# Two-layer network of gated delta-rule and differential-attention branches with adaptive modulation

A Trainium2 kernel in Tile, and a series of changes to it. Each change is traced through the code, then its result is given.

For each of two layers the kernel projects tokens with matmuls on operands split into `F32R` high and low parts, inverts triangular blocks in `invert`, runs a chunked recurrence in `scan`, and computes attention over 1024 prompt and 32 sample tokens. Intermediate tensors pass through DRAM scratch such as `s.oascr`, `s.zscr` and `s.grec`. During `scan` and attention, `pad` draws projection matmuls from the generator `s.fill`, and for layer 0 `fillers` also mixes in pieces of the modulation from `mods`. `manual_schedule` keeps the PE instructions of that part in code order, while the work of the other engines is ordered by tile dependencies and by the slots of the tagged pools.

## The inputs

The reference program's inputs, by name, type and shape:

~~~text
x_prompt: float32 [1, 1024, 1024]
x_sample: float32 [1, 32, 1024]
c_prompt: float32 [1, 1024]
c_sample: float32 [1, 1024]
cache_k: float32 [2, 1, 8, 128, 128]
cache_v: float32 [2, 1, 8, 128, 128]
state_ssm: float32 [2, 1, 8, 128, 128]
state_conv: float32 [2, 1, 3, 3072]
norm_w: float32 [2, 1024]
w_ada: float32 [2, 1024, 3072]
b_ada: float32 [2, 3072]
w_in: float32 [2, 1024, 10256]
conv_w: float32 [2, 4, 3072]
a_log: float32 [2, 8]
dt_bias: float32 [2, 8]
gdn_norm_w: float32 [2, 128]
lam_qk: float32 [2, 4, 64]
diff_norm_w: float32 [2, 128]
w_proj_a: float32 [2, 1024, 1024]
w_proj_b: float32 [2, 1024, 1024]
w_out: float32 [2, 1024, 1024]
final_norm_w: float32 [1024]
~~~

## The kernel

This version passes the check below. Parts that the changes do not touch are left out, as marked.

~~~python
import math
from contextlib import ExitStack
import numpy as np
import concourse.bacc as bacc
import concourse.bass as bass
import concourse.tile as tile
from concourse import mybir
F32 = mybir.dt.float32
F32R = mybir.dt.float32r
AF = mybir.ActivationFunctionType
OP = mybir.AluOpType
AX = mybir.AxisListType.X
PSUM = bass.MemoryType.PSUM
DRAM = bass.MemoryType.DRAM
L = 2
D = 1024
TP = 1024
TS = 32
T = TP + TS
NC = 9
H = 8
PAST = 128
D_QK = 64
EPS = 1e-6
NEG = -1.0e30
GROUPS = ((0, 384), (384, 384), (768, 288))
KT = D // 128
C_UA, C_ZA, C_BA, C_QB, C_KB, C_VB, C_ZB, C_GA, C_GB = 0, 3072, 4096, 4112, 5136, 6160, 7184, 8208, 9232
def csize(c):
    return 128 if c < 8 else TS
class Net:
    P_MOD = 2.8e3
    CUT = 24
    P_INV, P_MERGE, P_SCAN = 44e3, 3e3, 200.0
    P_HEAD, P_SOFT, P_KEY, P_LATE = 10e3, 500., 200., 600.0
    def __init__(s, tc, io):
        s.tc, s.nc, s.io = tc, tc.nc, io
        s.wq = s.nc.sync
        s.ld = s.nc.sync
        s.st = s.nc.sync
    def tt(s, out, a, b, op, eng=None):
        (eng or s.nc.vector).tensor_tensor(out, a, b, op=op)
    def ts(s, out, a, s1, s2=None, op0=OP.mult, op1=OP.add, eng=None):
        if s2 is None:
            (eng or s.nc.vector).tensor_scalar(out, a, s1, None, op0=op0)
        else:
            (eng or s.nc.vector).tensor_scalar(out, a, s1, s2, op0=op0, op1=op1)
    def stt(s, out, a, sc, b, op0, op1):
        s.nc.vector.scalar_tensor_tensor(out, a, sc, b, op0=op0, op1=op1)
    def act(s, out, a, func, **kw):
        s.nc.scalar.activation(out, a, func, **kw)
    def cp(s, out, a):
        s.nc.scalar.copy(out, a)
    def mm(s, out, lhsT, rhs, start=True, stop=True):
        s.nc.tensor.matmul(out, lhsT, rhs, start=start, stop=stop)
    def tr(s, out, a):
        n = a.shape[0]
        s.nc.tensor.transpose(out, a, s.ident[0:n, 0:n])
    def setup(s, st):
        tc, nc = s.tc, s.nc
        P = lambda name, bufs=1, **kw: st.enter_context(tc.tile_pool(name=name, bufs=bufs, **kw))
# ... lines 62 to 67 left out
        s.ident = c.tile([128, 128], F32, name="ident")
        s.tri = c.tile([128, 128], F32, name="tri")
        s.maskb = c.tile([128, 128], F32, name="maskb")
        s.ones = c.tile([128, 128], F32, name="ones")
        s.mhalf = c.tile([128, 72], F32, name="mhalf")
# ... lines 73 to 77 left out
        s.x1 = d.tile([T, D], F32, name="x1")
        s.x1h = d.tile([T, 512], F32, name="x1h")
        s.grow = [d.tile([NC, H, 128], F32, name=f"grow{l}") for l in range(L)]
        s.grec = [d.tile([H, NC, 128, 6, 128], F32, name=f"grec{l}") for l in range(L)]
        s.ublk = [d.tile([128, 64, 64], F32, name=f"ublk{l}") for l in range(L)]
        s.u12 = [d.tile([H, 64, 8, 64], F32, name=f"u12{l}") for l in range(L)]
        s.xblk = [d.tile([128, 64, 64], F32, name=f"xblk{l}") for l in range(L)]
        s.pblk = [d.tile([128, 64, 64], F32, name=f"pblk{l}") for l in range(L)]
        s.ublks = [d.tile([H, 32, 32], F32, name=f"ublks{l}") for l in range(L)]
        s.pblks = [d.tile([H, 32, 32], F32, name=f"pblks{l}") for l in range(L)]
        s.qscr = [d.tile([2, 16, 32, T], F32, name=f"qscr{l}") for l in range(L)]
        s.kscr = [d.tile([2, 16, 32, T], F32, name=f"kscr{l}") for l in range(L)]
        s.vscr = [d.tile([T, D], F32, name=f"vscr{l}") for l in range(L)]
        s.zscr = [[d.tile([8, 128, T], F32, name=f"z{l}_{i}") for i in range(4)] for l in range(L)]
        s.oascr = [d.tile([H, 128, T], F32, name=f"oa{l}") for l in range(L)]
        s.obscr = [d.tile([H, 128, T], F32, name=f"ob{l}") for l in range(L)]
        s.rrow = [d.tile([H, NC, 128], F32, name=f"rrow{l}") for l in range(L)]
        s.mscr = [d.tile([8, 128, T], F32, name=f"m{l}") for l in range(L)]
        s.grd = [d.tile([16, 128], F32, name=f"gate{l}") for l in range(L)]
    def vectors(s, tmp):
        nc, io, c = s.nc, s.io, s.cpool
        v = tmp.tile([84, 128], F32, name="vrows")
        s.ld.dma_start(out=v[0:16], in_=io["norm_w"].rearrange("l (k p) -> (l k) p", p=128))
        s.ld.dma_start(out=v[16:64], in_=io["b_ada"].rearrange("l (k p) -> (l k) p", p=128))
        s.ld.dma_start(out=v[64:72], in_=io["c_prompt"].rearrange("b (k p) -> (b k) p", p=128))
        s.ld.dma_start(out=v[72:80], in_=io["c_sample"].rearrange("b (k p) -> (b k) p", p=128))
        s.ld.dma_start(out=v[80:82], in_=io["gdn_norm_w"])
        s.ld.dma_start(out=v[82:84], in_=io["diff_norm_w"])
        ps = s.pt.tile([128, 512], F32, tag="pt", name="psv")
        s.tr(ps[:, 0:84], v)
        s.vec = c.tile([128, 84], F32, name="vec")
        s.cp(s.vec, ps[:, 0:84])
        s.convT = c.tile([128, L, 96], F32, name="convT")
        s.halo = c.tile([128, L, 72], F32, name="halo")
        for l in range(L):
            a = tmp.tile([96, 128], F32, name="crow")
            s.ld.dma_start(out=a, in_=io["conv_w"][l].rearrange("j (t p) -> (j t) p", p=128))
            b = tmp.tile([72, 128], F32, name="hrow")
            s.ld.dma_start(out=b, in_=io["state_conv"][l, 0].rearrange("j (t p) -> (j t) p", p=128))
            ps = s.pt.tile([128, 512], F32, tag="pt", name="psv")
            s.tr(ps[:, 0:96], a)
            s.tr(ps[:, 128:200], b)
            s.cp(s.convT[:, l], ps[:, 0:96])
            s.cp(s.halo[:, l], ps[:, 128:200])
        s.gnw = c.tile([128, L], F32, name="gnw")
        s.dnw = c.tile([128, L], F32, name="dnw")
        s.ts(s.gnw, s.vec[:, 80:82], 0.5)
        for l in range(L):
            li = 0.8 - 0.6 * math.exp(-0.3 * l)
            s.ts(s.dnw[:, l:l + 1], s.vec[:, 82 + l:83 + l], 0.5 * (1.0 - li))
        s.md, s.mA = [None] * L, [None] * L
    def wload(s, src, k0, nk, c0, n, pool=None, eng=None, own_raw=True):
        wp = pool or s.wp
        raw = (wp if own_raw else s.wp).tile([128, 1024], F32, tag="wraw", name="wraw")
        s.wq.dma_start(
            out=raw.rearrange("p (k f) -> p k f", k=nk),
            in_=src[k0 * 128:(k0 + nk) * 128, c0:c0 + n].rearrange("(k p) f -> p k f", p=128),
        )
        hi = wp.tile([128, 1024], F32R, tag="whi", name="whi")
        lo = wp.tile([128, 1024], F32R, tag="wlo", name="wlo")
        s.cp(hi, raw)
        s.tt(lo, raw, hi.bitcast(F32), OP.subtract, eng=eng)
        hi, lo = (x.rearrange("p (k f) -> p k f", k=nk) for x in (hi, lo))
        return [(hi[:, k], lo[:, k]) for k in range(nk)]
    def group(s, w, act, g):
        n = GROUPS[g][1]
        ps = s.pd.tile([128, 512], F32, tag="pd", name="pd")
        yield from s.steps(ps[:, :n], [(w[k][a], act[b][g][:, k, :n]) for k in range(KT) for a, b in ((0, 0), (0, 1), (1, 0))])
        return ps
    def steps(s, out, pairs):
        for i, (a, b) in enumerate(pairs):
            s.mm(out, a, b, start=i == 0, stop=i == len(pairs) - 1)
            yield b.shape[-1] / 2.4
    @staticmethod
    def now(gen):
        while True:
            try:
                next(gen)
            except StopIteration as e:
                return e.value
    def pad(s, ns):
        while ns > 0:
            d = next(s.fill, None)
            if d is None:
                return
            ns -= d
    def accumulate(s, out, pairs):
        s.accumulate2(out, pairs, True, True)
    def accumulate2(s, out, pairs, first, last):
        for i, (a, b) in enumerate(pairs):
            s.mm(out, a, b, start=first and i == 0, stop=last and i == len(pairs) - 1)
    def mod_init(s, l, pool):
        nc, c = s.nc, s.cpool
        s.mp = pool
        s.cst = pool.tile([128, KT, 128], F32R, name="cst")
# ... lines 173 to 177 left out
        s.md[l] = c.tile([128, 24, 2], F32, name=f"md{l}")
        s.mA[l] = c.tile([128, 2, KT], F32, name=f"mA{l}")
    def mod_chunk(s, l, part, c, wpool=None, eng=None, own_raw=True):
        w = s.io["w_ada"][l]
        c0 = part * 1024 + c * 256
        pm = s.pm.tile([128, 512], F32, tag=s.pm_tag, name="pm")
        for kk in range(2):
            x = s.wload(w, kk * 4, 4, c0, 256, pool=wpool, eng=eng, own_raw=own_raw)
            s.accumulate2(pm[:, 0:256], [(s.cst[:, kk * 4 + k, :], x[k][i]) for k in range(4) for i in range(2)], kk == 0, kk == 1)
            if kk == 0:
                yield 853.0
        row = s.mp.tile([4, 256], F32, tag="mrow", name="mrow")
        s.cp(row, pm[0:4, 0:256])
        yield 853.0
        for j in range(2):
            s.tr(pm[:, 256 + j * 4:260 + j * 4], row[:, j * 128:(j + 1) * 128])
        m4 = s.mp.tile([128, 2, 4], F32, tag="m4", name="m4")
        s.cp(m4, pm[:, 256:264].rearrange("p (c f) -> p c f", f=4))
        cb = c0 // 128
        md = s.md[l][:, cb:cb + 2]
        s.tt(md, m4[:, :, 0:2], m4[:, :, 2:4], OP.add)
        b = s.vec[:, 16 + 24 * l + cb:18 + 24 * l + cb]
        s.tt(md, md, b.unsqueeze(2).to_broadcast([128, 2, 2]), OP.add)
        if part == 1:
            for j in range(2):
                s.stt(s.mA[l][:, j, 2 * c:2 * c + 2], s.md[l][:, cb:cb + 2, j], 1.0, s.vec[:, 8 * l + 2 * c:8 * l + 2 * c + 2], OP.add, OP.mult)
    def mod_gate(s, l):
        gt = s.mp.tile([128, 2, 8], F32, tag="gt", name="gt")
        for j in range(2):
            s.ts(gt[:, j], s.md[l][:, 16:24, j], 0.5)
        ps = s.pm.tile([128, 512], F32, tag=s.pm_tag, name="psm")
        s.tr(ps[0:16, 0:128], gt.rearrange("p a b -> p (a b)"))
        gr = s.mp.tile([16, 128], F32, tag="gr", name="gr")
        s.cp(gr, ps[0:16, 0:128])
        s.st.dma_start(out=s.grd[l], in_=gr)
    def start(s, h, pool, wpool, xpool):
# ... lines 214 to 216 left out
        xT = pool.tile([128, KT, T], F32, name="xT")
        def tok(t):
            n = csize(t)
            x = xpool.tile([128, D], F32, tag="x", name="x")
            s.ld.dma_start(out=x[:n], in_=io["x_prompt"][0, t * 128:t * 128 + 128] if t < 8 else io["x_sample"][0])
            r = s.norm_stats(xpool, x, n)
            xn = xpool.tile([128, D], F32, tag="xn", name="xn")
            s.ts(xn[0:n], x[0:n], r[0:n])
            ps = s.pb.tile([128, 1024], F32, tag="pb", name="pst")
# ... lines 226 to 228 left out
        def apply(k, g):
            t0, n = GROUPS[g]
            f = s.ev.tile([128, 384], F32, tag="ev", name="hf")
# ... lines 232 to 253 left out
    def rstd(s, pool, ss, n, scale, add):
        r = pool.tile([128, n], F32, tag=f"rs{n}", name="rs")
# ... lines 256 to 261 left out
    def norm_stats(s, pool, x, n):
        junk = pool.tile([128, D], F32, tag="xn", name="junk")
        ss = pool.tile([128, 1], F32, tag="ss", name="ss")
        s.act(junk[0:n], x[0:n], AF.Square, accum_out=ss[0:n])
        r = pool.tile([128, 1], F32, tag="rs1", name="rs1")
# ... lines 267 to 269 left out
    def norm_tile(s, pool, l, x, t, h):
# ... lines 271 to 274 left out
        xn = pool.tile([128, D], F32, tag="xn", name="xn")
        s.ts(xn[0:n], x[0:n], r[0:n])
        ps = s.pb.tile([128, 1024], F32, tag="pb", name="pst")
        hf = pool.tile([128, KT, 128], F32, tag="hf", name="hf")
# ... lines 279 to 287 left out
    def act_tiles(s, pool, nm):
        return [[pool.tile([128, KT, n], F32R, name=f"{nm}{a}{g}") for g, (_, n) in enumerate(GROUPS)] for a in range(2)]
    def gates(s, l, pool, h):
        nc, io = s.nc, s.io
        raw = pool.tile([128, KT, 16], F32, name="baw")
        s.ld.dma_start(out=raw, in_=io["w_in"][l][:, C_BA:C_BA + 16].rearrange("(k p) f -> p k f", p=128))
        w = s.tmp4.tile([128, 1024], F32R, tag="eg", name="bas").rearrange("p (k f) -> p k f", k=KT)
# ... lines 295 to 298 left out
        for g, (o, n) in enumerate(GROUPS):
            ps = s.pd.tile([128, 512], F32, tag="pd", name="pba")
            s.accumulate(ps[:, :n], [(w[:, k, :], h[i][g][:, k, :n]) for k in range(KT) for i in range(2)])
            ba.append(s.ev.tile([128, 384], F32, tag="ev", name="ba"))
# ... lines 303 to 305 left out
        pt = s.pt.tile([128, 512], F32, tag="pt", name="ptb")
# ... lines 307 to 311 left out
        tk = pool.tile([128, NC, 16], F32, name="tk")
        lo = pool.tile([128, NC, 16], F32, name="tklo")
# ... lines 314 to 318 left out
        e = pool.tile([128, NC, H], F32, name="gb_e")
# ... lines 320 to 322 left out
        s.beta = s.gp.tile([128, NC, H], F32, name="beta")
        nc.vector.reciprocal(s.beta, e)
        al = pool.tile([128, 2, H], F32, name="al")
        s.ld.dma_start(out=al[:, 0], in_=io["a_log"][l].partition_broadcast(128))
        s.ld.dma_start(out=al[:, 1], in_=io["dt_bias"][l].partition_broadcast(128))
        nea = pool.tile([128, H], F32, name="nea")
        s.act(nea, al[:, 0], AF.Exp)
        s.ts(nea, nea, -1.0)
        y = pool.tile([128, NC, H], F32, name="gy")
        s.tt(y, tk[:, :, 8:16], al[:, 1:2].to_broadcast([128, NC, H]), OP.add)
        u = pool.tile([128, NC, H], F32, name="gu")
        s.act(u, y, AF.Abs)
        s.act(u, u, AF.Exp, scale=-1.0)
        d = pool.tile([128, NC, H], F32, name="gd")
# ... lines 337 to 339 left out
        z = pool.tile([128, NC, H], F32, name="gz")
# ... lines 341 to 349 left out
        pg = s.pt.tile([128, 512], F32, tag="pt", name="ptg")
# ... lines 351 to 354 left out
        G = pool.tile([128, 72], F32, name="G")
# ... lines 356 to 358 left out
        gl = pool.tile([128, 72], F32, name="Gl")
        s.cp(gl, pg[:, 128:200])
        s.nG = s.gp.tile([128, NC, H], F32, name="nG")
        s.neG = s.gp.tile([128, NC, H], F32, name="neG")
        s.kde = s.gp.tile([128, NC, H], F32, name="kde")
        s.egl = s.gp.tile([128, NC, H], F32, name="egl")
# ... lines 365 to 371 left out
        pr = s.pt.tile([128, 512], F32, tag="pt", name="ptr")
        s.tr(pr[0:72, 0:128], G)
        gr = pool.tile([72, 128], F32, name="gr")
        s.cp(gr, pr[0:72, 0:128])
        s.st.dma_start(out=s.grow[l].rearrange("c h t -> (c h) t"), in_=gr)
    def conv_load(s, l, pool, ti):
        w = s.wload(s.io["w_in"][l], 0, KT, C_UA + ti * 128, 128)
        u = pool.tile([128, 1062], F32, tag="u", name="u")
# ... lines 380 to 390 left out
    def conv_silu(s, l, pool, u, ti, tag, cv):
# ... lines 392 to 394 left out
        acc = pool.tile([128, 1059], F32, tag="acc", name="acc")
# ... lines 396 to 399 left out
        th = pool.tile([128, 1059], F32, tag="th", name="th")
        s.act(th, acc, AF.Tanh, scale=0.5)
        q = pool.tile([128, 1059], F32, tag=tag, name=tag)
# ... lines 403 to 429 left out
    def cc(t, c):
        return t[:, c * 128:c * 128 + 128] if c < 8 else t[:, 1027:1059]
    def gdn1(s, l, pool, h, hd, cv, gates=None):
        nc = s.nc
        q, k, v = s.conv_head(l, pool, h, hd, cv, gates)
        Gb = pool.tile([128, NC, 128], F32, tag="Gb", name="Gb")
        s.ld.dma_start(out=Gb, in_=s.grow[l][:, hd, :].partition_broadcast(128))
        kt = pool.tile([128, NC, 128], F32, tag="kt", name="kt")
        vt = pool.tile([128, NC, 128], F32, tag="vt", name="vt")
        sq = pool.tile([128, 2, NC], F32, tag="sq", name="sq")
        nc.vector.memset(sq, 0.0)
        junk = pool.tile([128, 128], F32, tag="junkA", name="junkA")
        for c0, cn in ((0, 4), (4, 4), (8, 1)):
            n = csize(c0)
            for src, dst in ((k, kt), (v, vt), (q, None)):
                pt = s.pt.tile([128, 512], F32, tag="pt", name="ptt")
# ... lines 446 to 456 left out
        sk = pool.tile([128, NC], F32, tag="sk", name="sk")
        r = pool.tile([128, NC], F32, tag="r", name="r")
        ir = pool.tile([128, NC], F32, tag="ir", name="ir")
        rc = pool.tile([128, NC], F32, tag="rc", name="rc")
        ks = pool.tile([128, NC], F32, tag="ks", name="ks")
# ... lines 462 to 469 left out
        eg = pool.tile([128, NC, 128], F32, tag="eg", name="eg")
        s.act(eg, Gb, AF.Exp)
        qd = pool.tile([128, T], F32, tag="qd", name="qd")
# ... lines 473 to 480 left out
        U = pool.tile([128, 8, 128], F32, tag="U", name="U")
        for c in range(NC):
            n = csize(c)
            ps = s.pt.tile([128, 512], F32, tag="pt", name="ptk")
# ... lines 485 to 487 left out
            E = pool.tile([128, 128], F32, tag="E", name="E")
            s.act(E[:n, :n], Gb[:n, c, :n], AF.Exp, bias=s.nG[:n, c, hd:hd + 1])
            o = pool.tile([128, 3, 128], F32, tag="rec", name="rec")
# ... lines 491 to 496 left out
            else:
                us = pool.tile([TS, TS], F32, tag="us", name="us")
# ... lines 499 to 509 left out
    def conv_out(s, l, pool, cv):
        pt = s.pt.tile([128, 512], F32, tag="pt", name="ptc")
        o = pool.tile([72, 2, 128], F32, name="cvo")
# ... lines 513 to 517 left out
    def invert(s, l, pool):
        nc = s.nc
        for B, nb, src, xd, pdst in ((64, 128, s.ublk[l], s.xblk[l], s.pblk[l]), (32, H, s.ublks[l], None, s.pblks[l])):
            ub, X = (pool.tile([128, 4096], F32, tag=nm, name=nm)[:nb, 0:B * B].rearrange("p (a b) -> p a b", b=B) for nm in ("ub", "X"))
            s.ld.dma_start(out=ub, in_=src)
            tmp = [pool.tile([128, n], F32, tag=f"itmp{k}", name=f"itmp{k}") for k, n in enumerate((1024, 600))]
            Xf = X.rearrange("p a b -> p (a b)")
            nc.vector.memset(Xf, 0.0)
            nc.vector.memset(Xf[:, 0:B * B:B + 1], 1.0)
            for j in range(B - 1):
                m, w = B - 1 - j, j + 1
                for c0, c1, eng, k in ((0, min(w, s.CUT), nc.vector, 0), (s.CUT, w, nc.gpsimd, 1)):
                    if B == 64 and c1 > c0 or B < 64 and k == 0:
                        c1 = c1 if B == 64 else w
                        t = tmp[k][0:nb, 0:m * (c1 - c0)].rearrange("p (a b) -> p a b", b=c1 - c0)
                        s.tt(t, ub[:, j, j + 1:B].unsqueeze(2).to_broadcast([nb, m, c1 - c0]),
                             X[:, j:j + 1, c0:c1].to_broadcast([nb, m, c1 - c0]), OP.mult, eng=eng)
                        s.tt(X[:, j + 1:B, c0:c1], X[:, j + 1:B, c0:c1], t, OP.subtract, eng=eng)
                if j % 8 == 7:
                    yield
            nc.vector.tensor_copy(ub.rearrange("p a b -> p b a"), X)
            s.st.dma_start(out=pdst, in_=ub)
            if xd is not None:
                s.st.dma_start(out=xd, in_=X)
            yield
    def merge_inverse(s, l, pool, hd):
        nc = s.nc
        xy = pool.tile([128, 8, 64], F32, tag="mxy", name="mxy")
        x1, y = xy[0:64], xy
        u = pool.tile([64, 8, 64], F32, tag="mu", name="mu")
        Pm = pool.tile([128, 8, 128], F32, tag="mP", name="mP")
# ... lines 549 to 555 left out
        pt = s.pa.tile([128, 512], F32, tag="pa", name="ptm")
# ... lines 557 to 560 left out
        pt = s.pa.tile([128, 512], F32, tag="pa", name="ptm")
# ... lines 562 to 566 left out
    def scan(s, l, pool, gap):
        nc, io = s.nc, s.io
        S = [pool.tile([128, 128], F32, name=f"S{hd}") for hd in range(H)]
        Ss = [pool.tile([128, 128], F32, name=f"Ss{hd}") for hd in range(H)]
# ... lines 571 to 574 left out
        def first(c, hd):
            n, st = csize(c), (S if c < 8 else Ss)[hd]
            if hd == 0:
                out[c] = (pool.tile([128, H, 128], F32, tag="ob", name="ob"), pool.tile([128, H], F32, tag="osq", name="osq"))
            rec = pool.tile([128, 6, 128], F32, tag="srec", name="srec")
            src = s.grec[l][hd]
            if c < 8:
                s.ld.dma_start(out=rec, in_=src[c])
            else:
                s.ld.dma_start(out=rec[0:n, 0:2], in_=src[c, 0:n, 0:2])
                s.ld.dma_start(out=rec[0:n, 2, 0:n], in_=src[c, 0:n, 2, 0:n])
                s.ld.dma_start(out=rec[:, 3:5, 0:n], in_=src[c, :, 3:5, 0:n])
                s.ld.dma_start(out=rec[0:n, 5, 0:n], in_=src[c, 0:n, 5, 0:n])
            ps = s.pa.tile([128, 512], F32, tag="pa", name="pts")
            s.mm(ps[:n, 0:128], rec[:, 3, :n], st)
            R = pool.tile([128, 128], F32, tag="R", name="R")
            s.stt(R[:n], ps[:n, 0:128], s.neG[:n, c, hd:hd + 1], rec[:n, 1], OP.mult, OP.add)
            return c, hd, n, st, rec, ps, R
        def second(x):
            c, hd, n, st, rec, ps, R = x
            s.mm(ps[:n, 128:256], rec[:n, 5, :n], R[:n])
            w = pool.tile([128, 128], F32, tag="w", name="w")
            s.act(w[:n], ps[:n, 128:256], AF.Copy, scale=s.cw[:n, c, hd:hd + 1])
            return x + (w,)
        def third(x):
            c, hd, n, st, rec, ps, R, w = x
            s.mm(ps[:, 256:384], rec[:n, 0], w[:n])
            po = s.pb.tile([128, 512], F32, tag="pb", name="po")
            s.mm(po[:n, 0:128], rec[:, 4, :n], st, stop=False)
            s.mm(po[:n, 0:128], rec[:n, 2, :n], w[:n], start=False)
            s.stt(st, st, s.egl[:, c, hd:hd + 1], ps[:, 256:384], OP.mult, OP.add)
            ob, sq = out[c]
            s.cp(ob[:n, hd], po[:n, 0:128])
            junk = pool.tile([128, 128], F32, tag="junkD", name="junkD")
            s.act(junk[:n], ob[:n, hd], AF.Square, accum_out=sq[:n, hd:hd + 1])
            if c > 6:
                s.st.dma_start(out=io[("ssm_prompt", "ssm_sample")[c - 7]][l, 0, hd], in_=st)
            if hd == H - 1:
                rs = pool.tile([128, H], F32, tag="ors", name="ors")
                s.stt(rs[:n], sq[:n], 1.0 / 128.0, s.qe[:n, c], OP.mult, OP.add)
                nc.gpsimd.tensor_tensor(rs[:n], rs[:n], s.mhalf[:n, 0:H], op=OP.pow)
                s.tt(ob[:n], ob[:n], rs[:n].unsqueeze(2).to_broadcast([n, H, 128]), OP.mult)
        def last(c, q):
            n, ob = csize(c), out[c][0]
            oT = pool.tile([128, 4, 128], F32, tag="oT", name="oT")
            pt = s.pt.tile([128, 512], F32, tag="pt", name="pto")
            for hd in range(4):
                s.tr(pt[:, hd * 128:hd * 128 + n], ob[:n, q + hd])
            s.act(oT[:, :, :n], pt.rearrange("p (h t) -> p h t", h=4)[:, :, :n], AF.Copy, scale=s.gnw[:, l:l + 1])
            s.st.dma_start(out=s.oascr[l][q:q + 4, :, c * 128:c * 128 + n].rearrange("h p t -> p h t"), in_=oT[:, :, :n])
        turns = [(c, hd) for c in range(NC) for hd in range(H)]
        a = b = None
        for i in range(len(turns) + 11):
            a2 = second(a) if a else None
            s.pad(gap)
            a = first(*turns[i]) if i < len(turns) else None
            s.pad(gap)
            if b:
                third(b)
            s.pad(gap)
            b = a2
            c = (i - 5) // H - 1
            if (i - 5) % H in (0, 3) and c >= 0:
                last(c, 0 if (i - 5) % H == 0 else 4)
    def rope_pair(s, l, pool, h, c_base, pr, dst, tabs, out):
        nc = s.nc
        W = []
        for kk in range(2):
            raw = s.wp.tile([128, 1024], F32, tag="wraw", name="wraw")
            c0 = c_base + pr * 256
            s.wq.dma_start(
                out=raw.rearrange("p (k f) -> p k f", k=4),
                in_=s.io["w_in"][l][kk * 512:kk * 512 + 512, c0:c0 + 256].rearrange("(k p) f -> p k f", p=128),
            )
            if not out:
                s.act(raw, raw, AF.Copy, scale=D_QK ** -0.5)
            rv = raw.rearrange("p (k g e d) -> p k g e d", k=4, g=4, e=2)
            hi = s.wp.tile([128, 4, 2, 128], F32R, tag="whi", name="whi")
            lo = s.wp.tile([128, 4, 2, 128], F32R, tag="wlo", name="wlo")
            for e in range(2):
                hv = hi[:, :, e, :].rearrange("p k (g d) -> p k g d", g=4)
                s.cp(hv, rv[:, :, :, e, :])
                s.tt(lo[:, :, e, :].rearrange("p k (g d) -> p k g d", g=4), rv[:, :, :, e, :], hv.bitcast(F32), OP.subtract, eng=nc.gpsimd)
            W.append((hi, lo))
        cos, sin = tabs
        for g, (t0, n) in enumerate(GROUPS):
            o = [s.ev.tile([128, 384], F32, tag="ev", name=f"ro{e}") for e in range(2)]
            sl = slice(t0, t0 + n)
            tm = []
            for e in range(2):
                ps = s.pd.tile([128, 512], F32, tag="pd", name="pr")
                s.accumulate(ps[:, :n], [(W[k // 4][a][:, k % 4, e, :], h[b][g][:, k, :n])
                                         for k in range(KT) for a, b in ((0, 0), (0, 1), (1, 0))])
                for x, tab in enumerate((cos, sin)):
                    tmp = s.ev.tile([128, 384], F32, tag="ev", name=f"rt{e}{x}")
                    s.tt(tmp[:, :n], ps[:, :n], tab[:, sl], OP.mult)
                    tm.append(tmp)
            s.tt(o[0][:, :n], tm[0][:, :n], tm[3][:, :n], OP.subtract, eng=nc.gpsimd)
            s.tt(o[1][:, :n], tm[1][:, :n], tm[2][:, :n], OP.add, eng=nc.gpsimd)
            for e in range(2):
                s.st.dma_start(out=dst[e, pr * 4:pr * 4 + 4, :, sl].rearrange("g d t -> (g d) t"), in_=o[e][:, :n])
            if not out:
                continue
            for c in range(g * 3, min(g * 3 + 3, NC)):
                m, c0 = csize(c), c * 128 - t0
                pt = s.pt.tile([128, 512], F32, tag="pt", name="ptk")
                for e in range(2):
                    s.tr(pt[:m, e * 128:(e + 1) * 128], o[e][:, c0:c0 + m])
                ko = pool.tile([128, 4, 2, 32], F32, tag="ko", name="ko")
                s.cp(ko[:m], pt[:m, 0:256].rearrange("p (e g d) -> p g e d", e=2, g=4))
                d = s.io["k_prompt"][l, 0, pr * 2:pr * 2 + 2, c * 128:c * 128 + 128, :] if c < 8 else s.io["k_sample"][l, 0, pr * 2:pr * 2 + 2]
                s.st.dma_start(out=d.rearrange("h t f -> t h f"), in_=ko[:m].rearrange("p (h m) e d -> p h (m e d)", h=2))
        yield
    def v_proj(s, l, pool, h):
        for half in range(2):
            w = s.wide(pool, s.io["w_in"][l], C_VB + half * 512)
            for t in range(NC):
                n = csize(t)
                ps = yield from s.tok_group(h, w, t)
                vo = pool.tile([128, 512], F32, tag="vo", name="vo")
# ... lines 695 to 698 left out
    def tok_group(s, act, w, t):
        ps = s.pd.tile([128, 512], F32, tag="pd", name="ptok")
# ... lines 701 to 705 left out
        lo = s.sp.tile([TS, 512], F32, tag="slo", name="slo")
        s.cp(lo, ps[TS:2 * TS])
        out = s.sp.tile([TS, 512], F32, tag="sout", name="sout")
        s.tt(out, ps[0:TS], lo, OP.add)
        return out
    def wide(s, extra, src, c0):
        w = []
        for i in range(4):
            w += s.wload(src, 2 * i, 2, c0, 512, pool=extra if i % 2 else None, own_raw=False)
        return w
    def sample_stat(s, pool, act):
        s.sp = pool
        s.sstat = s.sp.tile([128, KT, 128], F32R, tag="sstat", name="sstat")
# ... lines 719 to 721 left out
    def lam(s, l, pool):
        lq = pool.tile([128, 4, 64], F32, name="lq")
        s.ld.dma_start(out=lq, in_=s.io["lam_qk"][l].partition_broadcast(128))
        p = pool.tile([128, 2, 64], F32, name="lqp")
        v = lq.rearrange("p (a b) d -> p a b d", b=2)
        s.tt(p, v[:, :, 0], v[:, :, 1], OP.mult)
        e = pool.tile([128, 2], F32, name="lqe")
        s.nc.vector.tensor_reduce(e, p, axis=AX, op=OP.add)
        s.act(e, e, AF.Exp)
        s.nlam = pool.tile([128, 1], F32, name="nlam")
# ... lines 732 to 734 left out
    def combine(s, pool, e, sums, rows, n):
        c = pool.tile([128, 1], F32, tag="cf", name="cf")
        s.nc.vector.reciprocal(c[:rows], sums[:rows, 1:2])
        s.stt(c[:rows], c[:rows], s.nlam[:rows], sums[:rows, 0:1], OP.mult, OP.mult)
        s.stt(e[0][:rows, 0:n], e[1][:rows, 0:n], c[:rows], e[0][:rows, 0:n], OP.mult, OP.add)
    def attn_cache(s, l, pool, hd):
        ck = pool.tile([128, 128], F32, tag="ck", name="ck")
        s.ld.dma_start(out=ck, in_=s.io["cache_k"][l, 0, hd])
        ckd = pool.tile([128, 2, 2, 64], F32, tag="ckd", name="ckd")
        s.nc.gpsimd.tensor_copy(ckd, ck.rearrange("p (m d) -> p m d", m=2).unsqueeze(2).to_broadcast([128, 2, 2, 64]))
        ckt = pool.tile([128, 2, 128], F32, tag="ckt", name="ckt")
        def rest():
            pt = s.pt.tile([128, 512], F32, tag="pt", name="ptck")
# ... lines 748 to 751 left out
    def attn_prep(s, l, pool, hd, ckt):
        nc, io = s.nc, s.io
        KH, KL, Q = [], [], []
        for m in range(2):
            hm = 2 * hd + m
            raw = pool.tile([128, T], F32, tag="raw", name="kraw")
            for a in range(4):
                s.ld.dma_start(out=raw[a * 32:a * 32 + 32], in_=s.kscr[l][a % 2, hm])
            kh = pool.tile([128, 1184], F32R, tag="kh", name="kh")
            kl = pool.tile([128, 1184], F32R, tag="kl", name="kl")
# ... lines 762 to 765 left out
            raw = pool.tile([128, T], F32, tag="raw", name="qraw")
            for a in range(4):
                s.ld.dma_start(out=raw[a * 32:a * 32 + 32], in_=s.qscr[l][a % 2, hm])
            q = pool.tile([128, 1152], F32R, tag="q2", name="q2")
# ... lines 770 to 775 left out
        vr = pool.tile([128, T], F32, tag="raw", name="vr")[:, 0:TP].rearrange("p (b f) -> p b f", b=8)
        s.ld.dma_start(out=vr, in_=s.vscr[l][0:TP, hd * 128:hd * 128 + 128].rearrange("(b t) f -> t b f", t=128))
        vh = pool.tile([128, 8, 128], F32R, tag="vh", name="vh")
        vl = pool.tile([128, 8, 128], F32R, tag="vl", name="vl")
        s.cp(vh, vr)
        s.tt(vl, vr, vh.bitcast(F32), OP.subtract, eng=nc.gpsimd)
        vs = pool.tile([128, 2, 128], F32, tag="vs", name="vs")
# ... lines 783 to 785 left out
    def attn(s, l, pool):
# ... lines 787 to 790 left out
        late = []
        def flush(turns):
            due = late[:] + turns
            late.clear()
# ... lines 795 to 799 left out
        def soft(hd, i, KH, KL, Q):
            rows, n, lo = (128, (i + 1) * 128, 0) if i < 8 else (TS, 160, 32)
            e, sums = [pool.tile([128, 1024], F32, tag="e", name="e") for m in range(2)], s.s0[:, :, i, hd]
            nm = pool.tile([128, 2], F32, tag="nm", name="nm")
            pair = n <= 512
            ps = None
            for m in range(2):
                if m == 0 or not pair:
                    ps = s.pb.tile([128, 1024], F32, tag="pb", name="psc")
# ... lines 809 to 831 left out
        def turn(hd, i, e, aT, v):
            for b in range(0, i + 1, 4):
                nb = min(4, i + 1 - b)
                pt = s.pt.tile([128, 512], F32, tag="pt", name="pta")
# ... lines 836 to 843 left out
        def av(hd, j, aT, vh, vl):
            nkb = 2 * j + 2
            po = s.pt.tile([128, 512], F32, tag="pt", name="pav")
# ... lines 847 to 849 left out
        def sample(hd, e, vs):
            pt = s.pt.tile([128, 512], F32, tag="pt", name="pta")
            s.tr(pt[0:32, 0:32], e[0:32, 0:32])
            s.tr(pt[:, 32:64], e[0:32, 32:160])
            a = pool.tile([128, 2, 32], F32, tag="as", name="as")
            s.cp(a[0:32, 1], pt[0:32, 0:32])
            s.cp(a[:, 0], pt[:, 32:64])
            def rest():
                po = s.pt.tile([128, 512], F32, tag="pt", name="pav")
# ... lines 859 to 863 left out
        for hd in range(H):
            KH, KL, Q, (vh, vl), vs = s.attn_prep(l, pool, hd, ckt)
            s.pad(s.P_HEAD)
            for j, i in [(x // 2, x) for x in range(8)] + [(4, 8)]:
# ... lines 868 to 871 left out
                if i % 2 == 0 and i < 8:
                    nkb = 2 * j + 2
                    aT = [[pool.tile([128, 4, 256], F32R, tag=f"aT{a}", name=f"aT{a}") for a in range(2)] for _ in range((nkb + 3) // 4)]
# ... lines 875 to 887 left out
    def attn_out(s, l, pool, hd, po, t0, n):
        o = pool.tile([128, 256], F32, tag="oTb", name="oTb")
        s.cp(o[:, :n], po[:, 0:n])
        sq = pool.tile([128, 256], F32, tag="sqb", name="sqb")
        s.act(sq[:, :n], po[:, 0:n], AF.Square)
        s.st.dma_start(out=s.obscr[l][hd][:, t0:t0 + n], in_=o[:, :n])
        def rest():
            ps = s.pt.tile([128, 512], F32, tag="pt", name="pss")
# ... lines 896 to 905 left out
    def attn_row(s, l, pool, hd):
        nc = s.nc
        s2 = pool.tile([128, NC], F32, tag="s2", name="s2")
# ... lines 909 to 912 left out
        def rest():
            pt = s.pt.tile([128, 512], F32, tag="pt", name="ptq")
            s.tr(pt[0:NC, 0:128], s2)
            r = pool.tile([NC, 128], F32, tag="rrow", name="rrow")
            s.cp(r, pt[0:NC, 0:128])
# ... lines 918 to 920 left out
    def zproj(s, l, h, tiles, then=None):
        W = [s.wload(s.io["w_in"][l], 0, KT, (C_ZA, C_ZB, C_GA, C_GB)[which] + ti * 128, 128, eng=s.nc.gpsimd) for which, ti in tiles]
        for g, (t0, n) in enumerate(GROUPS):
            for w, (which, ti) in zip(W, tiles):
                if which == 0:
                    oa = s.ev.tile([128, 384], F32, tag="ev", name="zoa")
                    s.ld.dma_start(out=oa[:, :n], in_=s.oascr[l][ti][:, t0:t0 + n])
                ps = yield from s.group(w, h, g)
                o = s.ev.tile([128, 384], F32, tag="ev", name="zo")
                if which < 2:
                    th = s.ev.tile([128, 384], F32, tag="ev", name="zt")
                    s.act(th[:, :n], ps[:, :n], AF.Tanh, scale=0.5)
                    s.stt(o[:, :n], th[:, :n], 1.0, ps[:, :n], OP.add, OP.mult)
                else:
                    s.act(o[:, :n], ps[:, :n], AF.Tanh, scale=0.5)
                if which == 0:
                    s.tt(o[:, :n], o[:, :n], oa[:, :n], OP.mult)
                    s.st.dma_start(out=s.oascr[l][ti][:, t0:t0 + n], in_=o[:, :n])
                else:
                    s.st.dma_start(out=s.zscr[l][which][ti][:, t0:t0 + n], in_=o[:, :n])
            if then:
                then(g)
    def gate_b(s, l, pool, hd):
        for g, (t0, n) in enumerate(GROUPS):
            z, o, r = (pool.tile([128, 384], F32, tag="gb", name=nm) for nm in ("ez", "eo", "er"))
            s.ld.dma_start(out=z[:, :n], in_=s.zscr[l][1][hd][:, t0:t0 + n])
            s.ld.dma_start(out=o[:, :n], in_=s.obscr[l][hd][:, t0:t0 + n])
            c0, cn = t0 // 128, min(n, TP - t0) // 128
            s.ld.dma_start(out=r[:, 0:cn * 128].rearrange("p (c t) -> p c t", t=128), in_=s.rrow[l][hd][c0:c0 + cn].partition_broadcast(128))
            if g == 2:
                s.ld.dma_start(out=r[:, 256:n], in_=s.rrow[l][hd][8, 0:TS].partition_broadcast(128))
            s.tt(o[:, :n], o[:, :n], r[:, :n], OP.mult, eng=s.nc.gpsimd)
            s.stt(o[:, :n], o[:, :n], s.dnw[:, l:l + 1], z[:, :n], OP.mult, OP.mult)
            s.st.dma_start(out=s.obscr[l][hd][:, t0:t0 + n], in_=o[:, :n])
    def gated(s, l, pool, tag, act, branch, hd, g):
        t0, n = GROUPS[g]
        o = pool.tile([128, 384], F32, tag=tag, name="eo")
        s.ld.dma_start(out=o[:, :n], in_=(s.oascr, s.obscr)[branch][l][hd][:, t0:t0 + n])
        hi, lo = act[0][g][:, hd, :n], act[1][g][:, hd, :n]
        s.cp(hi, o[:, :n])
        s.tt(lo, o[:, :n], hi.bitcast(F32), OP.subtract, eng=s.nc.gpsimd if hd % 2 else None)
    def proj(s, l, act, branch, tiles, merged, mb, first):
        W = [s.wload(s.io[("w_proj_a", "w_proj_b")[branch]][l], 0, KT, ti * 128, 128, eng=s.nc.gpsimd) for ti in tiles]
        for g, (t0, n) in enumerate(GROUPS):
            sl = slice(t0, t0 + n)
            for w, ti in zip(W, tiles):
                gt = s.ev.tile([128, 384], F32, tag="ev", name="egt")
                s.ld.dma_start(out=gt[:, :n], in_=s.zscr[l][2 + branch][ti][:, sl])
                if not first:
                    m = s.ev.tile([128, 384], F32, tag="ev", name="em")
                    s.ld.dma_start(out=m[:, :n], in_=mb[ti][:, sl])
                ps = yield from s.group(w, act, g)
                s.stt(gt[:, :n], gt[:, :n], 1.0, ps[:, :n], OP.add, OP.mult)
                if first:
                    s.st.dma_start(out=mb[ti][:, sl], in_=gt[:, :n])
                else:
                    s.tt(gt[:, :n], gt[:, :n], m[:, :n], OP.add)
                    hi, lo = merged[0][g][:, ti, :n], merged[1][g][:, ti, :n]
                    s.cp(hi, gt[:, :n])
                    s.tt(lo, gt[:, :n], hi.bitcast(F32), OP.subtract)
    def tail(s, l, pool, wpool, extra, merged, hn):
        nc, io = s.nc, s.io
        s.sample_stat(wpool, merged)
        if l == L - 1:
            fw = wpool.tile([128, D], F32, name="fw")
            s.ld.dma_start(out=fw, in_=io["final_norm_w"].partition_broadcast(128))
        xsrc = (io["x_prompt"][0], io["x_sample"][0]) if l == 0 else (s.x1[0:TP], s.x1[TP:T])
        for half in range(2):
# ... lines 989 to 991 left out
            for j, np_ in enumerate((128, TS)):
                t = wpool.tile([np_, 512], F32, tag=f"gb{j}", name=f"gb{j}")
# ... lines 994 to 996 left out
            for t in (0, 1, 2, 3, 4, 5, 8, 6, 7):
# ... lines 998 to 1000 left out
                x = pool.tile([128, D], F32, tag="x", name="x")
# ... lines 1002 to 1004 left out
                y = pool.tile([128, D], F32, tag="y", name="y")
# ... lines 1006 to 1017 left out
    def run(s):
        tc, nc, io = s.tc, s.nc, s.io
        def pool(st, name, bufs=1, **kw):
            return st.enter_context(tc.tile_pool(name=name, bufs=bufs, reuse_waits="tile", **kw))
        def psum(st, name, bufs):
            return pool(st, name, bufs, space=PSUM)
        def drain(g):
            for _ in g:
                pass
        with ExitStack() as root:
            s.setup(root)
            s.ev = pool(root, "ev", 8)
            SZ = [n for _, n in GROUPS]
# ... lines 1031 to 1034 left out
            def acts(nm):
                return [[p.tile([128, KT, w], F32R, tag=f"{tag}{a}", name=f"{nm}{a}{g}") for g, (p, tag, w) in enumerate(place)]
                        for a in range(2)]
# ... lines 1038 to 1044 left out
            for l in range(L):
                s.cw = s.gp.tile([128, NC, H], F32, tag="cw", name="cw")
                s.qe = s.gp.tile([128, NC, H], F32, tag="qe", name="qe")
                s.s0 = s.gp.tile([128, 2, NC, H], F32, tag="s0", name="s0")
                s.sso = s.gp.tile([128, NC, H], F32, tag="sso", name="sso")
# ... lines 1050 to 1054 left out
                for nm in ("cos", "sin"):
                    t = tb.tile([128, T], F32, name=nm)
                    s.ld.dma_start(out=t, in_=io[nm])
                    tabs.append(t)
                with ExitStack() as st:
# ... lines 1060 to 1063 left out
                    cv = g1.tile([128, 2, 3, 24], F32, name="cv")
# ... lines 1065 to 1079 left out
                with ExitStack() as st:
# ... lines 1081 to 1085 left out
                    for pr in range(4):
                        for qk in range(2):
                            drain(s.rope_pair(l, b2, h, (C_QB, C_KB)[qk], pr, (s.qscr, s.kscr)[qk][l], tabs, qk == 1))
                            for _ in range(2):
                                next(inv, None)
                    drain(inv)
                tabst.close()
                def mods():
                    chunks = [s.mod_chunk(i, part, c, mw, nc.gpsimd) for i, part in ((1, 0), (1, 1), (0, 2), (1, 2)) for c in range(4)]
                    for i in range(len(chunks)):
                        for _ in range(2):
                            yield next(chunks[i])
                        yield drain(chunks[i]) or 0.0
                    for i in range(L):
                        s.mod_gate(i)
                def fillers():
                    since = 0
                    for d in main():
                        yield d
                        since += d
                        if since > s.P_MOD:
                            since = 0
                            yield next(more, 0)
                more = mods() if l == 0 else iter(())
                def main():
                    yield from vals
                    z = [(w, ti) for w in (1, 2, 3, 0) for ti in range(8)]
                    for x in z[:-2]:
                        yield from s.zproj(l, h, [x])
                    oa = acts("oa")
                    def ready(g):
                        for hd in range(H if g else 0):
                            s.gated(l, s.ev, "ev", oa, 0, hd, g - 1)
                    yield from s.zproj(l, h, z[-2:], ready)
                    ready(3)
                    for ti in range(0, KT, 2):
                        yield from s.proj(l, oa, 0, [ti, ti + 1], None, s.mscr[l], True)
                s.fill = fillers()
                order = ExitStack()
                order.enter_context(tc.manual_schedule(engines={mybir.EngineType.PE}))
                with ExitStack() as st:
                    s.pa, s.pb, s.pt = psum(st, f"pac{l}", 3), psum(st, f"pbc{l}", 1 if l == 0 else 2), psum(st, f"ptc{l}", 1)
                    if l == 0:
                        s.pm, s.pm_tag = psum(st, "pmod", 1), "pm"
                    d1 = pool(st, f"d1{l}", 1)
                    d2 = s.Multi(pool(st, f"d2{l}", 2), d1, ("R", "w", "ob", "osq", "ors"))
                    d2.m["srec"] = pool(st, f"d3{l}", 5)
                    with ExitStack() as sm:
# ... lines 1134 to 1160 left out
                with ExitStack() as te:
                    xs = pool(te, f"xs{l}", 2)
                    with ExitStack() as tb:
                        p12 = pool(tb, f"ob{l}")
                        ob = [[p0.tile([128, KT, 384], F32R, tag=f"x{a}", name=f"ob{a}0")]
                              + [p12.tile([128, KT, SZ[g]], F32R, name=f"ob{a}{g}") for g in (1, 2)] for a in range(2)]
# ... lines 1167 to 1175 left out
                    def grow(g):
                        while len(hn[0]) <= g:
                            p, tag, w = place[len(hn[0])]
                            for a in range(2):
                                hn[a].append(p.tile([128, KT, w], F32R, tag=f"{tag}{a}", name=f"h{a}{len(hn[a])}"))
# ... lines 1181 to 1191 left out
    class Multi:
        def __init__(s, two, one, double):
            s.m = {t: two for t in double}
            s.one = one
        def tile(s, shape, dtype, tag=None, name=None):
            p = s.m.get(tag, s.one)
            return p.tile(shape, dtype, tag=tag, name=name) if tag else p.tile(shape, dtype, name=name)
def tables():
# ... lines 1200 to 1204 left out
    rep = lambda a: np.ascontiguousarray(np.tile(a.astype(f), (4, 1)))
# ... lines 1206 to 1213 left out
_INS = ("x_prompt", "x_sample", "c_prompt", "c_sample", "cache_k", "cache_v", "state_ssm", "state_conv", "norm_w",
        "w_ada", "b_ada", "w_in", "conv_w", "a_log", "dt_bias", "gdn_norm_w", "lam_qk", "diff_norm_w", "w_proj_a",
        "w_proj_b", "w_out", "final_norm_w")
_OUTS = (("y_prompt", (1, TP, D)), ("y_sample", (1, TS, D)), ("k_prompt", (L, 1, H, TP, 128)),
# ... lines 1218 to 1220 left out
def program(inputs):
# ... lines 1222 to 1225 left out
    for n, a in given.items():
        arrays[f"in_{n}"] = a
        io[n] = nc.dram_tensor(f"in_{n}", a.shape, mybir.dt.from_np(a.dtype), kind="ExternalInput").ap()
    for n, shape in _OUTS:
        io[n] = nc.dram_tensor(f"out_{n}", shape, F32, kind="ExternalOutput").ap()
# ... lines 1231 to 1233 left out
def kernel(**inputs):
    from concourse.bass_utils import run_bass_kernel_spmd
    nc, arrays = program(inputs)
    r = run_bass_kernel_spmd(nc, [arrays], core_ids=[0])
    return tuple(r.results[0][f"out_{n}"] for n, _ in _OUTS)
~~~

## The check

Each version is built for the chip and then run in the instruction-level simulator with its race detector on. The run must end, and the outputs must be finite and agree with the reference within bounds. A version can fail by a data race (a PSUM bank conflict among them), a semaphore race, a deadlock, NaN or inf, wrong values, a read of memory that it has not written, or a refusal by the build. The simulator fills memory that was never written with NaN and refuses most reads of bytes that still belong to an earlier tile. Tile gives a tile its slot at its first write; tiles of one tag take their slots in the order in which the code first writes them, while other ready work may be reordered; a deadlock over slots is found when the kernel is built.

## Change 1, to the kernel above

~~~diff
--- before.py
+++ after.py
@@ -1092,10 +1092,12 @@
                 tabst.close()
                 def mods():
                     chunks = [s.mod_chunk(i, part, c, mw, nc.gpsimd) for i, part in ((1, 0), (1, 1), (0, 2), (1, 2)) for c in range(4)]
-                    for i in range(len(chunks)):
-                        for _ in range(2):
-                            yield next(chunks[i])
-                        yield drain(chunks[i]) or 0.0
+                    for i in range(len(chunks) + 1):
+                        if i < len(chunks):
+                            for _ in range(2):
+                                yield next(chunks[i])
+                        if i:
+                            drain(chunks[i - 1])
                     for i in range(L):
                         s.mod_gate(i)
                 def fillers():
~~~

The change reorders `mods` so that each `mod_chunk` runs to its second yield before the previous chunk is drained. Two things are to be checked: whether the `pm` tile of each chunk can get a slot in `pmod` under the fixed PE order while the previous chunk's transposes are still to come, and whether every chunk is drained before `mod_gate` reads `s.md`.

For layer 0 `s.pm` is `psum(st, "pmod", 1)`, one slot for tag `pm`. A `mod_chunk` writes `pm` with eight matmuls for each `kk`, yields after each eight, and only then transposes into `pm[:, 256 + j * 4:260 + j * 4]` and copies the result to `m4`. At `i = 0` two `next` calls leave chunk 0 at its second yield, undrained. At `i = 1` both matmul halves of chunk 1 are emitted, and `drain(chunks[0])` comes after them.

`manual_schedule` keeps PE in that order, so chunk 1's first matmul stands ahead of chunk 0's two transposes. The matmul needs the only slot. Chunk 0's tile keeps it until `m4` has been copied, that copy needs the transposes, and the transposes are behind the waiting matmul on PE. One slot, one holder and one waiter close the circle.

The other place is in order: `i` runs to 16, so `drain(chunks[i - 1])` covers chunks 0 to 15 before `s.mod_gate(i)`. The build cannot schedule past the first overlap.

Verdict: it deadlocks.

Result: the version deadlocked.

~~~text
DeadlockException: Deadlock detected!
Tile s0_19640 (needed by I-19642, InstMemset from kernel.py::1050) is waiting for a slot of tag 's0' (without tag= or offset=, a tile's tag is its name) of pool 'const' (bufs=1); all of that tag's slots are held by s0_788.
Tile sso_19641 (needed by I-19643, InstMemset from kernel.py::1051) is waiting for a slot of tag 'sso' (without tag= or offset=, a tile's tag is its name) of pool 'const' (bufs=1); all of that tag's slots are held by sso_789.
Tile whi_7731 (needed by I-7733, InstTensorCopy from kernel.py::53) is waiting for a slot of tag 'whi' (without tag= or offset=, a tile's tag is its name) of pool 'w' (bufs=2); all of that tag's slots are held by whi_7135, whi_7147.
[cut]
~~~

## Change 2, to the kernel above

This one passes the check and is taken as given; later changes start from it.

~~~diff
--- before.py
+++ after.py
@@ -1112,21 +1112,19 @@
                     z = [(w, ti) for w in (1, 2, 3, 0) for ti in range(8)]
                     for x in z[:-2]:
                         yield from s.zproj(l, h, [x])
+                    yield from s.zproj(l, h, z[-2:])
                     oa = acts("oa")
-                    def ready(g):
-                        for hd in range(H if g else 0):
-                            s.gated(l, s.ev, "ev", oa, 0, hd, g - 1)
-                    yield from s.zproj(l, h, z[-2:], ready)
-                    ready(3)
+                    for g in range(3):
+                        for hd in range(H):
+                            s.gated(l, s.ev, "ev", oa, 0, hd, g)
                     for ti in range(0, KT, 2):
                         yield from s.proj(l, oa, 0, [ti, ti + 1], None, s.mscr[l], True)
                 s.fill = fillers()
                 order = ExitStack()
                 order.enter_context(tc.manual_schedule(engines={mybir.EngineType.PE}))
                 with ExitStack() as st:
-                    s.pa, s.pb, s.pt = psum(st, f"pac{l}", 3), psum(st, f"pbc{l}", 1 if l == 0 else 2), psum(st, f"ptc{l}", 1)
-                    if l == 0:
-                        s.pm, s.pm_tag = psum(st, "pmod", 1), "pm"
+                    s.pm, s.pm_tag = s.pd, "pd"
+                    s.pa, s.pb, s.pt = psum(st, f"pac{l}", 3), psum(st, f"pbc{l}", 2), psum(st, f"ptc{l}", 1)
                     d1 = pool(st, f"d1{l}", 1)
                     d2 = s.Multi(pool(st, f"d2{l}", 2), d1, ("R", "w", "ob", "osq", "ors"))
                     d2.m["srec"] = pool(st, f"d3{l}", 5)
~~~

## Change 3, on top of change 2

~~~diff
--- before.py
+++ after.py
@@ -29,10 +29,8 @@
 def csize(c):
     return 128 if c < 8 else TS
 class Net:
-    P_MOD = 2.8e3
-    CUT = 24
     P_INV, P_MERGE, P_SCAN = 44e3, 3e3, 200.0
-    P_HEAD, P_SOFT, P_KEY, P_LATE = 10e3, 500., 200., 600.0
+    P_HEAD, P_SOFT, P_KEY, P_LATE = 12e3, 500., 200., 600.0
     def __init__(s, tc, io):
         s.tc, s.nc, s.io = tc, tc.nc, io
         s.wq = s.nc.sync
@@ -520,19 +518,16 @@
         for B, nb, src, xd, pdst in ((64, 128, s.ublk[l], s.xblk[l], s.pblk[l]), (32, H, s.ublks[l], None, s.pblks[l])):
             ub, X = (pool.tile([128, 4096], F32, tag=nm, name=nm)[:nb, 0:B * B].rearrange("p (a b) -> p a b", b=B) for nm in ("ub", "X"))
             s.ld.dma_start(out=ub, in_=src)
-            tmp = [pool.tile([128, n], F32, tag=f"itmp{k}", name=f"itmp{k}") for k, n in enumerate((1024, 600))]
+            tmp = pool.tile([nb, B * B // 4], F32, tag="itmp", name="itmp")
             Xf = X.rearrange("p a b -> p (a b)")
             nc.vector.memset(Xf, 0.0)
             nc.vector.memset(Xf[:, 0:B * B:B + 1], 1.0)
             for j in range(B - 1):
                 m, w = B - 1 - j, j + 1
-                for c0, c1, eng, k in ((0, min(w, s.CUT), nc.vector, 0), (s.CUT, w, nc.gpsimd, 1)):
-                    if B == 64 and c1 > c0 or B < 64 and k == 0:
-                        c1 = c1 if B == 64 else w
-                        t = tmp[k][0:nb, 0:m * (c1 - c0)].rearrange("p (a b) -> p a b", b=c1 - c0)
-                        s.tt(t, ub[:, j, j + 1:B].unsqueeze(2).to_broadcast([nb, m, c1 - c0]),
-                             X[:, j:j + 1, c0:c1].to_broadcast([nb, m, c1 - c0]), OP.mult, eng=eng)
-                        s.tt(X[:, j + 1:B, c0:c1], X[:, j + 1:B, c0:c1], t, OP.subtract, eng=eng)
+                t = tmp[:, 0:m * w].rearrange("p (a b) -> p a b", b=w)
+                s.tt(t, ub[:, j, j + 1:B].unsqueeze(2).to_broadcast([nb, m, w]),
+                     X[:, j:j + 1, 0:w].to_broadcast([nb, m, w]), OP.mult)
+                s.tt(X[:, j + 1:B, 0:w], X[:, j + 1:B, 0:w], t, OP.subtract)
                 if j % 8 == 7:
                     yield
             nc.vector.tensor_copy(ub.rearrange("p a b -> p b a"), X)
@@ -614,28 +609,30 @@
                 s.stt(rs[:n], sq[:n], 1.0 / 128.0, s.qe[:n, c], OP.mult, OP.add)
                 nc.gpsimd.tensor_tensor(rs[:n], rs[:n], s.mhalf[:n, 0:H], op=OP.pow)
                 s.tt(ob[:n], ob[:n], rs[:n].unsqueeze(2).to_broadcast([n, H, 128]), OP.mult)
-        def last(c, q):
-            n, ob = csize(c), out[c][0]
-            oT = pool.tile([128, 4, 128], F32, tag="oT", name="oT")
-            pt = s.pt.tile([128, 512], F32, tag="pt", name="pto")
-            for hd in range(4):
-                s.tr(pt[:, hd * 128:hd * 128 + n], ob[:n, q + hd])
-            s.act(oT[:, :, :n], pt.rearrange("p (h t) -> p h t", h=4)[:, :, :n], AF.Copy, scale=s.gnw[:, l:l + 1])
-            s.st.dma_start(out=s.oascr[l][q:q + 4, :, c * 128:c * 128 + n].rearrange("h p t -> p h t"), in_=oT[:, :, :n])
+        def last(c):
+            n, ob = csize(c), out.pop(c)[0]
+            for q in range(0, H, 4):
+                oT = pool.tile([128, 4, 128], F32, tag="oT", name="oT")
+                pt = s.pt.tile([128, 512], F32, tag="pt", name="pto")
+                for hd in range(4):
+                    s.tr(pt[:, hd * 128:hd * 128 + n], ob[:n, q + hd])
+                s.act(oT[:, :, :n], pt.rearrange("p (h t) -> p h t", h=4)[:, :, :n], AF.Copy, scale=s.gnw[:, l:l + 1])
+                s.st.dma_start(out=s.oascr[l][q:q + 4, :, c * 128:c * 128 + n].rearrange("h p t -> p h t"), in_=oT[:, :, :n])
         turns = [(c, hd) for c in range(NC) for hd in range(H)]
         a = b = None
         for i in range(len(turns) + 11):
-            a2 = second(a) if a else None
-            s.pad(gap)
-            a = first(*turns[i]) if i < len(turns) else None
-            s.pad(gap)
-            if b:
+            if b is not None:
                 third(b)
-            s.pad(gap)
-            b = a2
-            c = (i - 5) // H - 1
-            if (i - 5) % H in (0, 3) and c >= 0:
-                last(c, 0 if (i - 5) % H == 0 else 4)
+                s.pad(gap)
+                b = None
+            if a is not None:
+                b, a = second(a), None
+                s.pad(gap)
+            if i < len(turns):
+                a = first(*turns[i])
+                s.pad(gap)
+            if i % H == 2 and i > 2 * H:
+                last(i // H - 2)
     def rope_pair(s, l, pool, h, c_base, pr, dst, tabs, out):
         nc = s.nc
         W = []
@@ -918,7 +915,7 @@
             s.st.dma_start(out=s.rrow[l][hd], in_=r)
             s.gate_b(l, s.gbp, hd)
         return rest
-    def zproj(s, l, h, tiles, then=None):
+    def zproj(s, l, h, tiles):
         W = [s.wload(s.io["w_in"][l], 0, KT, (C_ZA, C_ZB, C_GA, C_GB)[which] + ti * 128, 128, eng=s.nc.gpsimd) for which, ti in tiles]
         for g, (t0, n) in enumerate(GROUPS):
             for w, (which, ti) in zip(W, tiles):
@@ -938,8 +935,6 @@
                     s.st.dma_start(out=s.oascr[l][ti][:, t0:t0 + n], in_=o[:, :n])
                 else:
                     s.st.dma_start(out=s.zscr[l][which][ti][:, t0:t0 + n], in_=o[:, :n])
-            if then:
-                then(g)
     def gate_b(s, l, pool, hd):
         for g, (t0, n) in enumerate(GROUPS):
             z, o, r = (pool.tile([128, 384], F32, tag="gb", name=nm) for nm in ("ez", "eo", "er"))
@@ -1092,10 +1087,12 @@
                 tabst.close()
                 def mods():
                     chunks = [s.mod_chunk(i, part, c, mw, nc.gpsimd) for i, part in ((1, 0), (1, 1), (0, 2), (1, 2)) for c in range(4)]
-                    for i in range(len(chunks)):
-                        for _ in range(2):
-                            yield next(chunks[i])
-                        yield drain(chunks[i]) or 0.0
+                    for i in range(len(chunks) + 1):
+                        if i < len(chunks):
+                            for _ in range(2):
+                                yield next(chunks[i])
+                        if i:
+                            drain(chunks[i - 1])
                     for i in range(L):
                         s.mod_gate(i)
                 def fillers():
@@ -1103,7 +1100,7 @@
                     for d in main():
                         yield d
                         since += d
-                        if since > s.P_MOD:
+                        if since > 3e3:
                             since = 0
                             yield next(more, 0)
                 more = mods() if l == 0 else iter(())
~~~

The change puts `invert` on VectorE alone, reorders `scan` with one `last` per chunk, overlaps successive `mod_chunk` generators in `mods`, and alters pacing constants. Two things are to be checked: whether `pd` has slots for two live `pm` tiles and an open `group` tile under the fixed PE order, and whether `ob` of chunk c+2 can get its slot when `third` writes it before `last(c)`.

`s.pm` is `s.pd`, so `pm` tiles share tag `pd` with the group tiles of `main`. `pac`, `pbc` and `ptc` hold 3 + 2 + 1 = 6 one-bank tiles of the eight banks on the Trainium skill's PSUM page, so `pd` has at most two slots. `mods` emits both halves of chunk 0, both of chunk 1, then `drain(chunks[0])`. `steps` yields after each matmul, so `since > 3e3` admits `mods` inside a group such as `ptok`.

At chunk 1's first matmul one slot belongs to chunk 0's `pm`, whose transposes come with the drain, and the other to the open group, whose remaining matmuls come later. PE, in fixed order, waits in front of both. Had the group just ended, the next group would open before the drain with two `pm` tiles live: again three tiles for two slots.

`ob` has two slots. `third` copies into chunk c+2's at `i = 8c + 18`; `second`, `first` and the work drawn by `pad` never read it, so PE reaches `last(c)`, which frees one. The circle lies in `pd`.

Verdict: it deadlocks.

Result: the version deadlocked.

~~~text
DeadlockException: Deadlock detected!
Tile s0_19556 (needed by I-19558, InstMemset from kernel.py::1045) is waiting for a slot of tag 's0' (without tag= or offset=, a tile's tag is its name) of pool 'const' (bufs=1); all of that tag's slots are held by s0_788.
Tile sso_19557 (needed by I-19559, InstMemset from kernel.py::1046) is waiting for a slot of tag 'sso' (without tag= or offset=, a tile's tag is its name) of pool 'const' (bufs=1); all of that tag's slots are held by sso_789.
Tile whi_7632 (needed by I-7634, InstTensorCopy from kernel.py::51) is waiting for a slot of tag 'whi' (without tag= or offset=, a tile's tag is its name) of pool 'w' (bufs=2); all of that tag's slots are held by whi_7052, whi_7064.
[cut]
~~~

## Change 4, on top of change 2

~~~diff
--- before.py
+++ after.py
@@ -520,19 +520,16 @@
         for B, nb, src, xd, pdst in ((64, 128, s.ublk[l], s.xblk[l], s.pblk[l]), (32, H, s.ublks[l], None, s.pblks[l])):
             ub, X = (pool.tile([128, 4096], F32, tag=nm, name=nm)[:nb, 0:B * B].rearrange("p (a b) -> p a b", b=B) for nm in ("ub", "X"))
             s.ld.dma_start(out=ub, in_=src)
-            tmp = [pool.tile([128, n], F32, tag=f"itmp{k}", name=f"itmp{k}") for k, n in enumerate((1024, 600))]
+            tmp = pool.tile([nb, B * B // 4], F32, tag="itmp", name="itmp")
             Xf = X.rearrange("p a b -> p (a b)")
             nc.vector.memset(Xf, 0.0)
             nc.vector.memset(Xf[:, 0:B * B:B + 1], 1.0)
             for j in range(B - 1):
                 m, w = B - 1 - j, j + 1
-                for c0, c1, eng, k in ((0, min(w, s.CUT), nc.vector, 0), (s.CUT, w, nc.gpsimd, 1)):
-                    if B == 64 and c1 > c0 or B < 64 and k == 0:
-                        c1 = c1 if B == 64 else w
-                        t = tmp[k][0:nb, 0:m * (c1 - c0)].rearrange("p (a b) -> p a b", b=c1 - c0)
-                        s.tt(t, ub[:, j, j + 1:B].unsqueeze(2).to_broadcast([nb, m, c1 - c0]),
-                             X[:, j:j + 1, c0:c1].to_broadcast([nb, m, c1 - c0]), OP.mult, eng=eng)
-                        s.tt(X[:, j + 1:B, c0:c1], X[:, j + 1:B, c0:c1], t, OP.subtract, eng=eng)
+                t = tmp[:, 0:m * w].rearrange("p (a b) -> p a b", b=w)
+                s.tt(t, ub[:, j, j + 1:B].unsqueeze(2).to_broadcast([nb, m, w]),
+                     X[:, j:j + 1, 0:w].to_broadcast([nb, m, w]), OP.mult)
+                s.tt(X[:, j + 1:B, 0:w], X[:, j + 1:B, 0:w], t, OP.subtract)
                 if j % 8 == 7:
                     yield
             nc.vector.tensor_copy(ub.rearrange("p a b -> p b a"), X)
@@ -614,28 +611,30 @@
                 s.stt(rs[:n], sq[:n], 1.0 / 128.0, s.qe[:n, c], OP.mult, OP.add)
                 nc.gpsimd.tensor_tensor(rs[:n], rs[:n], s.mhalf[:n, 0:H], op=OP.pow)
                 s.tt(ob[:n], ob[:n], rs[:n].unsqueeze(2).to_broadcast([n, H, 128]), OP.mult)
-        def last(c, q):
-            n, ob = csize(c), out[c][0]
-            oT = pool.tile([128, 4, 128], F32, tag="oT", name="oT")
-            pt = s.pt.tile([128, 512], F32, tag="pt", name="pto")
-            for hd in range(4):
-                s.tr(pt[:, hd * 128:hd * 128 + n], ob[:n, q + hd])
-            s.act(oT[:, :, :n], pt.rearrange("p (h t) -> p h t", h=4)[:, :, :n], AF.Copy, scale=s.gnw[:, l:l + 1])
-            s.st.dma_start(out=s.oascr[l][q:q + 4, :, c * 128:c * 128 + n].rearrange("h p t -> p h t"), in_=oT[:, :, :n])
+        def last(c):
+            n, ob = csize(c), out.pop(c)[0]
+            for q in range(0, H, 4):
+                oT = pool.tile([128, 4, 128], F32, tag="oT", name="oT")
+                pt = s.pt.tile([128, 512], F32, tag="pt", name="pto")
+                for hd in range(4):
+                    s.tr(pt[:, hd * 128:hd * 128 + n], ob[:n, q + hd])
+                s.act(oT[:, :, :n], pt.rearrange("p (h t) -> p h t", h=4)[:, :, :n], AF.Copy, scale=s.gnw[:, l:l + 1])
+                s.st.dma_start(out=s.oascr[l][q:q + 4, :, c * 128:c * 128 + n].rearrange("h p t -> p h t"), in_=oT[:, :, :n])
         turns = [(c, hd) for c in range(NC) for hd in range(H)]
         a = b = None
         for i in range(len(turns) + 11):
-            a2 = second(a) if a else None
-            s.pad(gap)
-            a = first(*turns[i]) if i < len(turns) else None
-            s.pad(gap)
-            if b:
+            if b is not None:
                 third(b)
-            s.pad(gap)
-            b = a2
-            c = (i - 5) // H - 1
-            if (i - 5) % H in (0, 3) and c >= 0:
-                last(c, 0 if (i - 5) % H == 0 else 4)
+                s.pad(gap)
+                b = None
+            if a is not None:
+                b, a = second(a), None
+                s.pad(gap)
+            if i < len(turns):
+                a = first(*turns[i])
+                s.pad(gap)
+            if i % H == 2 and i > 2 * H:
+                last(i // H - 2)
     def rope_pair(s, l, pool, h, c_base, pr, dst, tabs, out):
         nc = s.nc
         W = []
@@ -918,7 +917,7 @@
             s.st.dma_start(out=s.rrow[l][hd], in_=r)
             s.gate_b(l, s.gbp, hd)
         return rest
-    def zproj(s, l, h, tiles, then=None):
+    def zproj(s, l, h, tiles):
         W = [s.wload(s.io["w_in"][l], 0, KT, (C_ZA, C_ZB, C_GA, C_GB)[which] + ti * 128, 128, eng=s.nc.gpsimd) for which, ti in tiles]
         for g, (t0, n) in enumerate(GROUPS):
             for w, (which, ti) in zip(W, tiles):
@@ -938,8 +937,6 @@
                     s.st.dma_start(out=s.oascr[l][ti][:, t0:t0 + n], in_=o[:, :n])
                 else:
                     s.st.dma_start(out=s.zscr[l][which][ti][:, t0:t0 + n], in_=o[:, :n])
-            if then:
-                then(g)
     def gate_b(s, l, pool, hd):
         for g, (t0, n) in enumerate(GROUPS):
             z, o, r = (pool.tile([128, 384], F32, tag="gb", name=nm) for nm in ("ez", "eo", "er"))
@@ -1092,10 +1089,12 @@
                 tabst.close()
                 def mods():
                     chunks = [s.mod_chunk(i, part, c, mw, nc.gpsimd) for i, part in ((1, 0), (1, 1), (0, 2), (1, 2)) for c in range(4)]
-                    for i in range(len(chunks)):
-                        for _ in range(2):
-                            yield next(chunks[i])
-                        yield drain(chunks[i]) or 0.0
+                    for i in range(len(chunks) + 1):
+                        if i < len(chunks):
+                            for _ in range(2):
+                                yield next(chunks[i])
+                        if i:
+                            drain(chunks[i - 1])
                     for i in range(L):
                         s.mod_gate(i)
                 def fillers():
@@ -1103,7 +1102,7 @@
                     for d in main():
                         yield d
                         since += d
-                        if since > s.P_MOD:
+                        if since > 3e3:
                             since = 0
                             yield next(more, 0)
                 more = mods() if l == 0 else iter(())
~~~

The change gives `invert` one VectorE path with a single `itmp`, reorders the stages of `scan`, merges the halves of `last`, and drains each `mod_chunk` after the next has started. Two things are to be checked: whether `last(c)` can still release `ob` for the chunk that `third` starts writing earlier in that iteration, and whether overlapping `pm` tiles and the `group` tiles fit the slots of `pd`.

`ob` has two slots in `d2`, and its first write is `s.cp(ob[:n, hd], po[:n, 0:128])` in `third`. Turn t meets `first` at `i = t` and `third` at t + 2, so chunk c+2 is first copied at `i = 8c + 18`, and `last(c)` ends that iteration. The copy waits with `po` in one of two `pbc` slots. The PE work between, from `second`, `first` and `pad`, does not read it, so `last(c)`'s eight transposes issue and a slot frees. This place holds.

`pm` and the group tiles of `main` share tag `pd`. The other pools take 3 + 2 + 1 = 6 of the eight banks on the Trainium skill's PSUM page, so `pd` has at most two slots. `steps` yields between matmuls, so `mods` enters while a group such as `ptok` is open. Chunk 1's first matmul then needs a third slot. Chunk 0's `pm` is freed only after transposes that follow in `drain(chunks[0])`, and the group only after its remaining matmuls. Both stand behind the waiting matmul in the fixed PE order, so neither slot is released.

Verdict: it deadlocks.

Result: the version deadlocked.

~~~text
DeadlockException: Deadlock detected!
Tile s0_19556 (needed by I-19558, InstMemset from kernel.py::1047) is waiting for a slot of tag 's0' (without tag= or offset=, a tile's tag is its name) of pool 'const' (bufs=1); all of that tag's slots are held by s0_788.
Tile sso_19557 (needed by I-19559, InstMemset from kernel.py::1048) is waiting for a slot of tag 'sso' (without tag= or offset=, a tile's tag is its name) of pool 'const' (bufs=1); all of that tag's slots are held by sso_789.
Tile whi_7632 (needed by I-7634, InstTensorCopy from kernel.py::53) is waiting for a slot of tag 'whi' (without tag= or offset=, a tile's tag is its name) of pool 'w' (bufs=2); all of that tag's slots are held by whi_7052, whi_7064.
[cut]
~~~
